# A change to a kernel

A Trainium2 kernel in raw Bass. Each change is traced through the code before it is run; then its result is given, and at the end why.

## The inputs

From the reference program:

~~~python
D_MODEL = 1024
BATCH = 1
SEQ = 256
DEPTH = 1
PLE_DIM = 256
HEAD_DIM = 64
NSA_HEADS = 8
NSA_KV_GROUPS = 2
NSA_GROUP_SIZE = NSA_HEADS // NSA_KV_GROUPS
NSA_CMP_LEN = 32
NSA_CMP_STRIDE = 16
NSA_SLC_BLOCK = 64
NSA_SLC_TOPK = 16
NSA_LOCAL_BLOCKS = 2
NSA_WINDOW = 512
DSA_HEADS = 8
IDX_HEADS = 8
IDX_DIM = 32
DSA_TOPK_MAX = 256
Q_BLOCK = 128
REL_BUCKETS = 32
REL_MAX_EXACT = 16
REL_MAX_DIST = 128
N_EXPERTS = 32
TOP_K = 4
D_FF = 1024
SWIGLU_LIMIT = 7.0
SWIGLU_ALPHA = 1.702
MOE_ROWS = 256
EPS = 1e-6
NEG_INF = -1e30
NSA_W = NSA_HEADS * HEAD_DIM
DSA_W = DSA_HEADS * HEAD_DIM
IN_SPLITS = (NSA_W, 6 * NSA_KV_GROUPS * HEAD_DIM, 3 * NSA_HEADS, DSA_W, DSA_W, DSA_W,
             IDX_HEADS * IDX_DIM, IDX_DIM, IDX_HEADS, D_MODEL, D_MODEL)
D_IN = sum(IN_SPLITS)
kernel_name = "hybrid_nsa_dsa_moe_block"
_drawn_inputs = setup_inputs
def setup_inputs(seed: int = 0) -> dict:
    key = jax.random.key(seed)
    ks = jax.random.split(key, 32)
    f32 = jnp.float32
    def nrm(k, shape, fan_in):
        return jax.random.normal(k, shape, f32) * (fan_in ** -0.5)
    def gain(k, shape):
        return 1.0 + 0.1 * jax.random.normal(k, shape, f32)
    L, dh = DEPTH, HEAD_DIM
    return {
        "x": jax.random.normal(ks[0], (BATCH, SEQ, D_MODEL), f32),
        "p": jax.random.normal(ks[1], (DEPTH, BATCH, SEQ, PLE_DIM), f32),
        "w_in": nrm(ks[2], (L, D_MODEL, D_IN), D_MODEL),
        "g_mix": gain(ks[3], (L, D_MODEL)),
        "g_q_nsa": gain(ks[4], (L, dh)),
        "g_k_nsa": gain(ks[5], (L, dh)),
        "g_q_dsa": gain(ks[6], (L, dh)),
        "g_k_dsa": gain(ks[7], (L, dh)),
        "pe_ck": 0.5 * jax.random.normal(ks[8], (L, NSA_CMP_LEN, dh), f32),
        "w_ck1": nrm(ks[9], (L, NSA_CMP_LEN, dh, dh), NSA_CMP_LEN * dh),
        "w_ck2": nrm(ks[10], (L, dh, dh), dh),
        "pe_cv": 0.5 * jax.random.normal(ks[11], (L, NSA_CMP_LEN, dh), f32),
        "w_cv1": nrm(ks[12], (L, NSA_CMP_LEN, dh, dh), NSA_CMP_LEN * dh),
        "w_cv2": nrm(ks[13], (L, dh, dh), dh),
        "w_branch_a": nrm(ks[14], (L, NSA_W, D_MODEL), NSA_W),
        "w_branch_b": nrm(ks[15], (L, DSA_W, D_MODEL), DSA_W),
        "w_out": nrm(ks[16], (L, D_MODEL, D_MODEL), D_MODEL),
        "rel_bias": 0.5 * jax.random.normal(ks[17], (REL_BUCKETS, NSA_HEADS + DSA_HEADS), f32),
        "g_ffn": gain(ks[18], (L, D_MODEL)),
        "w_router": nrm(ks[19], (L, D_MODEL, N_EXPERTS), D_MODEL),
        "b_router": 0.01 * jax.random.normal(ks[20], (L, N_EXPERTS), f32),
        "w_e1": nrm(ks[21], (L, N_EXPERTS, D_MODEL, 2 * D_FF), D_MODEL),
        "b_e1": 0.01 * jax.random.normal(ks[22], (L, N_EXPERTS, 2 * D_FF), f32),
        "w_e2": nrm(ks[23], (L, N_EXPERTS, D_FF, D_MODEL), D_FF),
        "b_e2": 0.01 * jax.random.normal(ks[24], (L, N_EXPERTS, D_MODEL), f32),
        "g_ple": gain(ks[25], (L, D_MODEL)),
        "w_ple": nrm(ks[26], (L, PLE_DIM, D_MODEL), PLE_DIM),
        "w_ple_gate": nrm(ks[27], (L, D_MODEL, D_MODEL), D_MODEL),
    }
def setup_inputs(seed=0):
    import zlib
    import numpy as np
    out = dict(_drawn_inputs(seed))
    spreads = {}
    factors = {'b_router': 2.967, 'b_e1': 8.0, 'b_e2': 8.0, 'g_ple': 3.34}
    for name, (base, spread) in spreads.items():
        noise = np.random.default_rng([zlib.crc32(name.encode()), seed]).standard_normal(out[name].shape)
        drawn = base * np.exp(spread * noise) if base else spread * noise
        out[name] = __import__('jax').numpy.asarray(drawn.astype(out[name].dtype))
    for name, factor in factors.items():
        out[name] = (out[name] * factor).astype(out[name].dtype)
    return out
~~~

## The kernel

This version passes the check below. Parts that the changes do not touch are left out, as marked.

~~~python
import math
from contextlib import ExitStack
import numpy as np
import concourse.bass as bass
from concourse import mybir
F32 = mybir.dt.float32
BF16 = mybir.dt.bfloat16
I32 = mybir.dt.int32
ALU = mybir.AluOpType
ACT = mybir.ActivationFunctionType
AX = mybir.AxisListType
P = 128
SEQ, DM = 256, 1024
TT = SEQ // P
KT = DM // P
DH, HEADS, GROUPS, HPG = 64, 8, 2, 4
CMP_LEN, CMP_STRIDE = 32, 16
NCMP = (SEQ - CMP_LEN) // CMP_STRIDE + 1
CMP_SEEN = [(P * (t + 1) - CMP_LEN) // CMP_STRIDE + 1 for t in range(TT)]
IH, ID = 8, 32
KEEP = 64
BUCKETS, MAX_EXACT, MAX_DIST = 32, 16, 128
NE, TOPK, DFF = 32, 4, 1024
LIMIT, ALPHA = 7.0, 1.702
EPS = 1e-6
NEG = -1e30
BLOCKED, TAKEN = -3e38, -3.4e38
PLE = 256
SLOTS = 64
ROUNDS = SEQ // SLOTS
PIECES = 6
PLE_AFTER = 12
NS = 9
PLE_AT = PLE_AFTER * PIECES
REST_SLOTS = [0, 1, 2, 3, 6, 7]
UP = 4
RUN = 2
RUN2 = 4
O_NQ, O_KV, O_NG, O_DQ, O_DK, O_DV, O_IQ, O_IK, O_IW, O_GA = 0, 512, 1280, 1304, 1816, 2328, 2840, 3096, 3128, 3136
ZW = O_GA
CHUNKS = [(O_IQ, O_GA - O_IQ), (O_DQ, 512), (O_DK, 512), (O_NQ, 512), (O_KV, 512), (O_KV + 512, O_DQ - O_KV - 512),
          (O_DV, 512), (O_GA, 512), (O_GA + 512, 512), (O_GA + 1024, 512), (O_GA + 1536, 512)]
NZ = len(CHUNKS)
C_IX, C_DQ, C_DK, C_NQ, C_N1, C_N2, C_DV, C_G = range(8)
ORDER = ["T:G", "T:X0", "T:X1", "T:X2", "T:X3", "Z0", "ER", "Z1", "T:IX0", "T:IX1", "Z2", "I", "T:DQ0", "T:DQ1", "Z3",
         "T:DK0", "T:DK1", "Z4", "T:NQ0", "T:NQ1", "Z5", "Z6", "T:K0", "T:K1", "T:R0", "T:R1", "T:PE"]
UNITS = [("dsa", t, j) for t in (0, 1) for j in range(4)] + [(b, t, j) for t in (0, 1) for j in range(4) for b in ("slc", "win")]
NU = len(UNITS)
STEPS = NU + 4
STAGE_AT = {1: "HID", 5: "CMPKV", 7: "T:KC", 8: "T:CS"}
HIDDEN_AT, KEYS_AT, NORMED_AT, C_SOFT = 3, 5, 6, 9
C_AFTER = 8
TJOBS = [x for x in ORDER if x.startswith("T:")]
for _u in range(STEPS):
    if STAGE_AT.get(_u, "").startswith("T:"):
        TJOBS.append(STAGE_AT[_u])
    if 3 <= _u < NU + 3:
        TJOBS += [f"U{_u - 3}"] + (["T:C0", "T:C1"] if _u - 3 == C_AFTER else [])
NT = len(TJOBS)
LATE = [(c, t, k) for c in range(C_G, NZ) for t in range(TT) for k in range(KT)]
LATE_OF = []
for _u in range(STEPS):
    _n = 3 if _u < 16 else 1 if _u < NU else 2
    LATE_OF.append(LATE[:_n])
    LATE = LATE[_n:]
assert not LATE
WBUF = [0, 1, 2, 0, 1, 2, 0, 1, 0, 2, 3]
NITEM = 16
GATED = [(0, 0, 512), (0, 512, 512), (1, 0, 512), (1, 512, 256), (1, 768, 256)]
def item_of(u):
    return u if u < 8 else 8 + (u - 8) // 2
def block_kernel(nc, io, out):
    ctx = ExitStack()
    with ctx:
        def sb(name, words):
            return ctx.enter_context(nc.sbuf_tensor(name, [P, words], F32))
        def sem(name):
            return ctx.enter_context(nc.semaphore(name))
# ... lines 79 to 85 left out
        ps = [ctx.enter_context(nc.psum_tensor(f"ps{b}", [P, 512], F32)) for b in range(8)]
        class Take:
            def __init__(self, t, at=0):
                self.t, self.at = t, at
            def __call__(self, *shape, parts=P, dt=F32):
                n = int(np.prod(shape))
                words = n if dt != BF16 else (n + 1) // 2
# ... lines 93 to 102 left out
        def bc(ap, n):
            return ap.unsqueeze(len(ap.shape)).to_broadcast(list(ap.shape) + [n])
        def bm(ap, n):
            s = list(ap.shape)
            return ap.unsqueeze(1).to_broadcast([s[0], n] + s[1:])
# ... lines 108 to 123 left out
        S = m(TT, SLOTS, dt=BF16)
# ... lines 125 to 137 left out
        PT = w(2, 4, P)
# ... lines 139 to 167 left out
        L = ring[:, 22528:24576].rearrange("p (b h s) -> p b h s", b=4, h=2)
        hTv = hT[:, :].rearrange("p (k t) -> p k t", k=KT)
        x = xres[:, :].rearrange("p (t d) -> p t d", t=TT)
        gates = gat[:, :].rearrange("p (t n) -> p t n", t=TT)
        oTv = oT[:, :].rearrange("p (m j t) -> p m j t", m=2, j=4)
        wa = wbuf[:, 0:4096].rearrange("p (j n) -> p j n", j=4)
        wb = wbuf[:, 4096:8192].rearrange("p (j n) -> p j n", j=4)
        wo = wbuf[:, 8192:16384].rearrange("p (k n) -> p k n", k=KT)
        merged, mtmp = xn, sq
# ... lines 177 to 196 left out
        ERW = 384
        er_dram = nc.dram_tensor("rel_rows", [16, ERW], F32).ap()
        er_rep = nc.dram_tensor("rel_rows_repeated", [16, P, ERW], F32).ap()
# ... lines 200 to 204 left out
        gates_ready, zeroed, x_sq, x_rs, t_ps, t_ev, z_ps, z_ev = (
            sem(n) for n in ("gates_ready", "zeroed", "x_sq", "x_rs", "t_ps", "t_ev", "z_ps", "z_ev"))
# ... lines 207 to 215 left out
        pr_ps, pr_used, mg_ready, wo_ps, x2_ready, f_sq, f_rs = (
            sem(n) for n in ("pr_ps", "pr_used", "mg_ready", "wo_ps", "x2_ready", "f_sq", "f_rs"))
# ... lines 218 to 220 left out
        dve_ch, pool_ch, act_ch = sem("dve_chain"), sem("pool_chain"), sem("act_chain")
        class Chain:
            def __init__(self, eng, s):
                self.eng, self.s, self.n = eng, s, 0
            def __call__(self, ins):
                self.n += 1
                ins.then_inc(self.s, 1)
                self.eng.wait_ge(self.s, self.n)
        NORMS = [("dq", O_DQ, 8, 2, DH ** -0.5), ("dk", O_DK, 8, 3, 1.0), ("nq", O_NQ, 8, 0, DH ** -0.5),
                 ("ks", O_KV + 256, 2, 1, 1.0), ("kw", O_KV + 512, 2, 1, 1.0)]
        NORM_CHUNK = [C_DQ, C_DK, C_NQ, C_N1, C_N2]
        def expert_sems(tag):
            names = ("pieces_used", "s_ready", "sel_ready", "xe_ps", "xe_ready", "gc_ready", "lin_ready", "glu_ready", "sig_ready",
                     "act_ready", "at_ps", "at_ready", "wst_ps", "ws_ready", "wst_ready", "out_ready")
            return {n: sem(f"{n}_{tag}") for n in names}
# ... lines 236 to 240 left out
        def position(n):
            return n if n < PLE_AT else n + 1
        def place(g, j, i, late):
            at = PIECES * j + i + late
            first_uses = 1 - (late and at % NS == PLE_AT % NS)
            return at % NS, g * 32 + 16 * (at // NS + first_uses)
        def load(eng, e, i, at, signal):
            if i < UP:
                eng.dma_start(slots[at].rearrange("p (r n) -> p r n", r=RUN), w1[e, i]).then_inc(signal, 16)
            else:
                eng.dma_start(slots[at].rearrange("p (r n) -> p r n", r=RUN2), w2[e, i - UP]).then_inc(signal, 16)
        def load_first(eng, n):
            eng_slot = position(n) % NS
            load(eng, n // PIECES, n % PIECES, eng_slot, piece[eng_slot])
        def rows_of(k):
            at = (k // RUN) * RUN * P + k % RUN
            return slice(at, at + RUN * P - RUN + 1, RUN)
# ... lines 258 to 261 left out
            def gather(start=False):
                for k in range(KT):
                    if start and k % 4 == 0:
                        te.wait_ge(hp_ready, 3 + k // 4)
                    for t in range(TT):
                        for q in range(3):
                            l = mm(O[:, k * SLOTS:(k + 1) * SLOTS], hp[:, q, t, rows_of(k)], S[:, t, :],
                                   start=t == 0 and q == 0, stop=t == TT - 1 and q == 2)
                l.then_inc(s["xe_ps"], 1)
            def scatter(start=False):
                for t in range(TT):
                    for n in range(2):
                        h = slice(n * SLOTS, (n + 1) * SLOTS)
                        l = mm(ps[4 + 2 * t + n][:, :], wST[h, t * P:(t + 1) * P], oe[h, :], start=start, stop=False, skip_group_check=True)
                return l
# ... lines 277 to 326 left out
                def three(g, late, start=False):
                    for j in range(3):
                        visit(g * 3 + j, lambda i: place(g, j, i, late), start=start and j == 0)
# ... lines 330 to 362 left out
        def ple_act(sc):
            sc.wait_ge(pt_ps, 1)
            nc.scalar.copy(pT, ps[3][:, :].rearrange("p (k t) -> p k t", k=2)).then_inc(pt_ev, 1)
            for i in range(4):
                sc.wait_ge(pl_ps, i + 1)
                nc.scalar.copy(pl[:, i // 2, (i % 2) * 512:(i % 2 + 1) * 512], ps[(0, 1, 3, 0)[i]][:, :]).then_inc(pl_ev, 1)
# ... lines 369 to 373 left out
            def visit(it):
                sc.wait_ge(s["gc_ready"], it + 1)
                nc.scalar.activation(sg, gc, ACT.Sigmoid, scale=ALPHA).then_inc(s["sig_ready"], 1)
                sc.wait_ge(s["wst_ps"], it + (1 + a["pre"]))
                nc.scalar.copy(wST, ps[3][:, 0:TT * P]).then_inc(s["wst_ready"], 1)
                sc.wait_ge(s["at_ps"], it + 1)
                nc.scalar.copy(actT.rearrange("p j t -> p (j t)"), ps[3][:, :]).then_inc(s["at_ready"], 1)
                sc.wait_ge(s["pieces_used"], it * PIECES + PIECES)
                nc.scalar.copy(oe, ps[2][:, :]).then_inc(s["out_ready"], 1)
# ... lines 383 to 391 left out
        def expert_dve(ve, a):
            s, col, d = a["s"], a["col"], nc.vector
            i1 = iota1[:, 0, :]
            def one_hot(c):
                for t in range(TT):
                    l = d.tensor_scalar(S[:, t, :], i1, rank[:, t, c], None, ALU.is_equal)
                l.then_inc(s["s_ready"], 1)
            def pick(e):
                d.tensor_copy(sel, idmod[0:96, e].to_broadcast([96, SLOTS])).then_inc(s["sel_ready"], 1)
            def take_rows():
                d.tensor_tensor(xeT, ps[2][:, :].rearrange("p (k c) -> p k c", k=KT), bc(gT[:, 16:24], SLOTS), ALU.mult).then_inc(s["xe_ready"], 1)
# ... lines 403 to 413 left out
            with ve.Fori(0, a["visits"]) as it:
# ... lines 415 to 423 left out
                ve.wait_ge(s["lin_ready"], it + 1)
                d.scalar_tensor_tensor(lin, lin, 1.0, gc, ALU.add, ALU.mult).then_inc(s["glu_ready"], 1)
                ve.wait_ge(s["glu_ready"], it + 1)
                ve.wait_ge(s["sig_ready"], it + 1)
# ... lines 428 to 433 left out
        def largest(eng):
            eng.wait_ge(ranks_taken, 1)
            return eng.value_load(cmaxi[0:1, 0:1], min_val=0, max_val=SEQ)
        with nc.Block() as block:
            @block.sync
            def _(sp):
                sp.dma_start(x[:, :, :], io["x"][0].rearrange("(t p) d -> p t d", p=P)).then_inc(ld_x, 16)
                w_in = io["w_in"][0].rearrange("(k p) n -> p k n", p=P)
                for c, (o, n) in enumerate(CHUNKS):
# ... lines 443 to 445 left out
                    if before:
                        sp.wait_ge(z_ps, 2 * (before[-1] + 1))
                    if WBUF[c] == 3:
                        sp.wait_ge(h_ps, 1)
# ... lines 450 to 463 left out
                    if c == 2:
                        for a, name in enumerate(("w_ck1", "w_cv1")):
                            sp.dma_start(wck1[:, a], io[name][0].rearrange("(l q) d e -> (q d) l e", q=2)).then_inc(ld_ck, 16)
                sp.wait_ge(z_ps, 2 * (NZ - 2))
                for g in range(2):
                    sp.dma_start(wa[g * DH:(g + 1) * DH], io["w_branch_a"][0].rearrange("(g j d) n -> g d j n", g=2, j=4)[g]).then_inc(ld_wab, 16)
                sp.dma_start(wb[:, :, :], io["w_branch_b"][0].rearrange("(j p) n -> p j n", p=P)).then_inc(ld_wab, 16)
                sp.wait_ge(z_ps, 2 * NZ)
                sp.dma_start(wo[:, :, :], io["w_out"][0].rearrange("(k p) n -> p k n", p=P)).then_inc(ld_wo, 16)
                sp.wait_ge(o_ev, NITEM)
                for n in range(5):
# ... lines 475 to 515 left out
            def _(pool):
# ... lines 517 to 528 left out
                def rsqrt(dst, src, scale, done):
                    ch(g.tensor_scalar(dst, src, scale, EPS, ALU.mult, ALU.add))
                    n = src.shape
                    e = half[0:n[0], 0:int(np.prod(n[1:]))]
                    if len(n) == 3:
                        e = e.rearrange("p (a b) -> p a b", a=n[1])
                    g.tensor_tensor(dst, dst, e, ALU.pow).then_inc(done, 1)
# ... lines 536 to 560 left out
                pool.wait_ge(selm_ready, 2)
                pool.wait_ge(t_ps, TJOBS.index("T:R1") + 1)
                for u in range(8):
                    _, t, j = UNITS[u]
# ... lines 565 to 568 left out
                    g.tensor_tensor(Bd[u % 2][:, :, 0:n], bias[:, 8 + 2 * j:10 + 2 * j, o:o + n], bm(selm[:, t, 0:n], 2),
                                    ALU.add).then_inc(bd_ready, 1)
                    if u == 7:
                        pool.wait_ge(n_var, 6)
# ... lines 573 to 582 left out
                pool.wait_ge(p_sq, 1)
                g.tensor_scalar(rs, ssx, 1.0 / DM, EPS, ALU.mult, ALU.add).then_inc(p_rs, 1)
                pool.wait_ge(p_rs, 1)
                g.tensor_tensor(rs, rs, half[:, 0:2], ALU.pow).then_inc(p_rs, 1)
            @block.scalar
            def _(sc):
# ... lines 589 to 593 left out
                sc.dma_start(gffn, io["g_ffn"][0].rearrange("(q c) -> q c", c=RUN * P)).then_inc(ld_const, 16)
                def tjob(name):
                    n = TJOBS.index(name)
                    b = ps[4 + n % 2]
                    sc.wait_ge(t_ps, n + 1)
                    t = int(name[-1]) if name[-1].isdigit() else 0
                    tc = slice(t * P, (t + 1) * P)
                    kind = name[2:].rstrip("0123456789")
                    if kind == "G":
                        a.copy(gT, b[:, 0:24]).then_inc(t_ev, 1)
                        sc.wait_ge(t_ev, n + 1)
                    elif kind == "X":
                        for i in range(2):
                            k = 2 * t + i
                            l = a.activation(hTv[:, k, :], b[:, i * SEQ:(i + 1) * SEQ], ACT.Copy, scale=gT[:, k:k + 1])
                        l.then_inc(t_ev, 1)
                    elif kind == "IX":
                        sc.wait_ge(zeroed, 2)
                        a.copy(iqT[:, :, tc], b[:, 0:2 * P].rearrange("p (a t) -> p a t", a=2))
                        for i in range(4):
                            l = a.copy(ikZ[32 * i:32 * i + 32, i, tc], b[32 * i:32 * i + 32, 2 * P:3 * P])
                        l.then_inc(t_ev, 1)
                    elif kind in ("DQ", "NQ"):
                        q = qdT if kind == "DQ" else qaT
                        a.copy(q[:, :, tc], b[:, :].rearrange("p (j t) -> p j t", j=4)).then_inc(t_ev, 1)
                    elif kind == "DK":
                        v4 = b[:, :].rearrange("p (j t) -> p j t", j=4)
                        a.copy(kZd[0:DH, :, 0, tc], v4[0:DH])
                        a.copy(kZd[DH:P, :, 1, tc], v4[DH:P]).then_inc(t_ev, 1)
                    elif kind == "K":
                        for i, kz in enumerate((kZs, kZw)):
                            for g in range(2):
                                l = a.copy(kz[g * DH:(g + 1) * DH, g, tc], b[g * DH:(g + 1) * DH, i * P:(i + 1) * P])
                        l.then_inc(t_ev, 1)
                    elif kind == "R":
                        a.copy(rawT[:, :, :, tc], b[:, :].rearrange("p (a g t) -> p a g t", a=2, g=2)).then_inc(t_ev, 1)
                    elif kind == "PE":
                        a.copy(peT, b[:, 0:32].rearrange("p (a l) -> p a l", a=2)).then_inc(t_ev, 1)
                    elif kind == "KC":
                        for g in range(2):
                            l = a.copy(kcZ[g * DH:(g + 1) * DH, g, 0:NCMP], b[g * DH:(g + 1) * DH, 0:NCMP])
                        l.then_inc(t_ev, 1)
                    elif kind == "CS":
                        a.copy(csb, b[:, 0:2 * P].rearrange("p (t n) -> p t n", t=TT)).then_inc(t_ev, 1)
                    elif kind == "C":
                        a.copy(PcT[:, t], b[:, 0:2 * P].rearrange("p (a t) -> p a t", a=2)).then_inc(t_ev, 1)
                def stage_act(stage):
                    if stage.startswith("T:"):
                        tjob(stage)
                    elif stage == "HID":
                        sc.wait_ge(h_ps, 1)
                        a.activation(hsg, ps[7][0:DH, 0:60].rearrange("p (a n) -> p a n", a=2), ACT.Exp, scale=-1.0).then_inc(h_exp, 1)
                    elif stage == "CMPKV":
                        sc.wait_ge(kc_copied, 1)
                        sc.wait_ge(zeroed, 1)
                        for g in range(2):
                            for j in range(4):
                                l = a.copy(V4[32 * j:32 * j + 32, g, j, :], ps[6][32 * j:32 * j + 32, (2 + g) * DH:(3 + g) * DH])
                        l.then_inc(v4_ready, 1)
                for stage in ORDER:
                    if stage.startswith("T:"):
                        tjob(stage)
                    elif stage == "ER":
                        sc.wait_ge(er_ps, 1)
                        a.copy(erow, ps[6][0:16, 0:384]).then_inc(er_sb, 1)
                    elif stage[0] == "Z":
                        c = int(stage[1:])
                        o, n = CHUNKS[c]
                        for t in range(TT):
                            sc.wait_ge(z_ps, 2 * c + t + 1)
                            src = ps[2 * (c % 2) + t][:, 0:n]
                            if c == 0 and t == 0:
                                sc.wait_ge(x_rs, 1)
                            a.activation(z[:, t, o:o + n], src, ACT.Copy, scale=rs[:, t:t + 1]).then_inc(z_ev, 1)
                        if c == C_N2:
                            sc.wait_ge(z_ev, 2 * c + 2)
                            a.activation(gsig, z[:, :, O_NG:O_NG + 24], ACT.Sigmoid)
                    elif stage == "I":
                        for i in range(6):
                            sc.wait_ge(i_ps, i + 1)
                            if i >= 2:
                                sc.wait_ge(i_used, i - 1)
                            a.activation(rl[:, i % 2, :], ps[7 - i % 2][:, :], ACT.Relu).then_inc(i_rl, 1)
                def exps(u):
                    n = P * (UNITS[u][1] + 1)
                    sc.wait_ge(s_log, u + 1)
                    for h in range(2):
                        l = a.activation(L[:, u % 4, h, 0:n], L[:, u % 4, h, 0:n], ACT.Exp, bias=nmx[:, u % 4, h:h + 1], accum_out=ssum[:, u % 4, h:h + 1])
                    l.then_inc(s_exp, 1)
                def evac_p(u):
                    nb = UNITS[u][1] + 1
                    n = TJOBS.index(f"U{u}")
                    sc.wait_ge(t_ps, n + 1)
                    if u >= 2:
                        sc.wait_ge(o_ps, u - 1)
                    a.copy(PT[:, u % 2, 0:2 * nb, :], ps[4 + n % 2][:, 0:2 * nb * P].rearrange("p (a t) -> p a t", t=P)).then_inc(t_ev, 1)
                def evac_o(u):
                    if u >= 8 and (u - 8) % 2 == 0:
                        return
                    i = item_of(u)
                    kind, t, j = UNITS[u]
                    sc.wait_ge(o_ps, u + 1)
                    a.copy(oTv[:, 1 if i < 8 else 0, j, t * P:(t + 1) * P], ps[6 + i % 2][:, 0:P]).then_inc(o_ev, 1)
                def late_copies(u):
                    for c, t, k in LATE_OF[u]:
                        if k == KT - 1:
                            o = CHUNKS[c][0] - O_GA
                            sc.wait_ge(st_er, 16)
                            sc.wait_ge(z_ps, 2 * c + t + 1)
                            a.activation(gates[:, t, o:o + 512], ps[t][:, :], ACT.Copy, scale=rs[:, t:t + 1]).then_inc(z_ev, 1)
                for u in range(STEPS):
                    if u < NU:
# ... lines 706 to 722 left out
                late_copies(STEPS - 1)
                sc.wait_ge(z_ev, 2 * NZ)
                for t in range(TT):
                    a.activation(gates[:, t, :], gates[:, t, :], ACT.Sigmoid).then_inc(gates_ready, 1)
                def merged_copy(n):
                    k = NT + n
                    sc.wait_ge(t_ps, k + 1)
                    t, k0 = n // 2, 4 * (n % 2)
                    a.copy(hTv[:, k0:k0 + 4, t * P:(t + 1) * P], ps[4 + k % 2][:, :].rearrange("p (k t) -> p k t", k=4)).then_inc(t_ev, 1)
                def x_copy(n):
                    k = NT + 4 + n
                    sc.wait_ge(t_ps, k + 1)
                    if n == 0:
                        sc.wait_ge(wo_ps, 2)
                    t, k0 = n // 2, 4 * (n % 2)
                    a.copy(xT[t][:, k0:k0 + 4, :], ps[4 + k % 2][:, :].rearrange("p (k t) -> p k t", k=4)).then_inc(t_ev, 1)
                def hi(t):
                    sc.wait_ge(f_rs, t + 1)
                    for n in range(2):
                        c = slice(n * 512, (n + 1) * 512)
                        a.activation(hp[:, 0, t, c], x[:, t, c], ACT.Copy, scale=rs[:, t:t + 1]).then_inc(h0_ready, 1)
                def mid(t):
                    for n in range(2):
                        sc.wait_ge(xr_ready, 2 * t + n + 1)
                        c = slice(n * 512, (n + 1) * 512)
                        a.copy(hp[:, 1, t, c], xr[t][:, c]).then_inc(h0_ready, 1)
# ... lines 749 to 783 left out
            def _(ve):
# ... lines 785 to 793 left out
                def norm_sq(n):
                    _, o, h, _, _ = NORMS[n]
                    ve.wait_ge(z_ev, 2 * (NORM_CHUNK[n] + 1))
                    src = z[:, :, o:o + h * DH]
                    ch(d.tensor_tensor(sq[:, :, 0:h * DH], src, src, ALU.mult))
                    d.tensor_reduce(r16[:, :, 0:h], sq[:, :, 0:h * DH].rearrange("p t (h e) -> p t h e", h=h), AX.X, ALU.add).then_inc(n_var, 1)
                def norm_mul(n, at):
                    name, o, h, g, s = NORMS[n]
# ... lines 802 to 818 left out
                def ch_sig(l):
                    qn_n[0] += 1
                    l.then_inc(qn_ready, 1)
                    ve.wait_ge(qn_ready, qn_n[0])
                qn_n = [0]
                ve.wait_ge(z_ev, 2)
                for t in range(TT):
                    d.tensor_copy(qn[:, t, 0:P].rearrange("p (r e) -> p r e", r=4), bm(z[:, t, O_IK:O_IK + ID], 4))
# ... lines 827 to 848 left out
                def topk(t):
                    ve.wait_ge(score_cut, t + 1)
                    n = P * (t + 1)
                    for r in range(KEEP // 8):
                        ch(d.max(m8, score[:, t, 0:n]))
                        ch(d.match_replace(score[:, t, 0:n], m8, score[:, t, 0:n], TAKEN))
                    d.tensor_scalar(selm[:, t, 0:n], score[:, t, 0:n], (BLOCKED + TAKEN) / 2, NEG, ALU.is_gt, ALU.mult).then_inc(selm_ready, 1)
                topk(0)
                norm_sq(2)
                ve.wait_ge(t_ps, TJOBS.index("T:DK1") + 1)
                norm_mul(2, 0)
                topk(1)
                norm_sq(3)
                ve.wait_ge(t_ps, TJOBS.index("T:NQ1") + 1)
                norm_mul(3, 0)
                norm_sq(4)
# ... lines 865 to 868 left out
                l.then_inc(dup_ready, 1)
                ve.wait_ge(t_ev, TJOBS.index("T:PE") + 1)
                for kv in range(2):
                    for q in range(2):
# ... lines 873 to 878 left out
                def mark(ins):
                    ch.n += 1
                    ins.then_inc(dve_ch, 1)
                    return ch.n
# ... lines 883 to 898 left out
                def compressed_end():
                    lv = [cL[:, t, :, 0:CMP_SEEN[t]] for t in range(TT)]
                    ve.wait_ge(c_exp, 2)
                    for t in range(TT):
                        l = mark(d.tensor_reduce(cst[:, t, 2, :], lv[t], AX.X, ALU.add))
                    ve.wait_ge(dve_ch, l)
                    ch(d.tensor_scalar(cst[:, :, 2, :], cst[:, :, 2, :], 1e-30, None, ALU.max))
                    ch(d.reciprocal(cst[:, :, 3, :], cst[:, :, 2, :]))
                    ch(d.tensor_tensor(cst[:, :, 3, :], cst[:, :, 3, :], gsig[:, :, 0:24:3], ALU.mult))
                    for t in range(TT):
                        d.tensor_tensor(P32[:, t, :, 0:CMP_SEEN[t]], lv[t], bc(cst[:, t, 3, :], CMP_SEEN[t]), ALU.mult).then_inc(c_ready, 1)
                ve.wait_ge(ld_bias, 16)
                for u in range(NU + 2):
# ... lines 912 to 957 left out
                    if u == KEYS_AT:
# ... lines 959 to 961 left out
                        kc = kcs[0:NCMP]
                        ch(d.tensor_tensor(kcq[0:NCMP], kc, kc, ALU.mult))
                        d.tensor_reduce(ckr[0:NCMP, 2:4], kcq[0:NCMP], AX.X, ALU.add).then_inc(n_var, 1)
                    if u == NORMED_AT:
                        ve.wait_ge(n_rs, 6)
                        ch(d.tensor_tensor(kcq[0:NCMP], kc, bc(ckr[0:NCMP, 0:2], DH), ALU.mult))
                        d.tensor_tensor(kcs[0:NCMP], kcq[0:NCMP], bm(gqk[0:NCMP, 1, :], 2), ALU.mult).then_inc(kcn_ready, 1)
                    if u == C_SOFT:
                        compressed()
                    if u == C_SOFT + 1:
                        compressed_end()
                for i in range(4):
                    t, n = i // 2, (i % 2) * 512
                    ve.wait_ge(pr_ps, i + 1)
                    ve.wait_ge(gates_ready, t + 1)
                    ch(d.tensor_tensor(mtmp[:, 0, :], ps[2 * (i % 2)][:, :], gates[:, t, n:n + 512], ALU.mult))
                    ch(d.tensor_tensor(mtmp[:, 1, :], ps[2 * (i % 2) + 1][:, :], gates[:, t, DM + n:DM + n + 512], ALU.mult))
                    d.tensor_tensor(merged[:, t, n:n + 512], mtmp[:, 0, :], mtmp[:, 1, :], ALU.add).then_inc(pr_used, 1)
                    ve.wait_ge(pr_used, i + 1)
                ve.wait_ge(ld_b1, 48)
                d.tensor_copy(b1p, b1f).then_inc(b1_sub, 1)
                ve.wait_ge(b1_sub, 1)
                def b1_rest(i, rows):
                    if i:
                        ve.wait_ge(b1_cast, i)
                    d.tensor_tensor(b1f[rows], b1f[rows], b1p[rows], ALU.subtract).then_inc(b1_sub, 1)
                b1_rest(0, slice(0, 2 * NE))
                ve.wait_ge(ld_route, 32)
                d.tensor_tensor(wr, wr, bc(gT[:, 16:24], NE), ALU.mult).then_inc(wr_ready, 1)
                def add(i):
                    t, c = i // 2, slice((i % 2) * 512, (i % 2 + 1) * 512)
                    ve.wait_ge(wo_ps, i + 1)
                    d.tensor_tensor(x[:, t, c], ps[i][:, :], x[:, t, c], ALU.add).then_inc(x2_ready, 1)
                def square(i):
                    t, c = i // 2, slice((i % 2) * 512, (i % 2 + 1) * 512)
                    ve.wait_ge(x2_ready, i + 1)
                    l = d.tensor_tensor_reduce(out=xr[t][:, c], in0=x[:, t, c], in1=x[:, t, c], scale=1.0 / DM,
                                               scalar=EPS if i % 2 == 0 else sm2[:, t, 0:1],
                                               op0=ALU.mult, op1=ALU.add, accum_out=sm2[:, t, 0:1] if i % 2 == 0 else ssx[:, t:t + 1])
                    if i % 2 == 0:
                        ch(l)
                    else:
                        l.then_inc(f_sq, 1)
                def remainder(t, n):
                    c = slice(n * 512, (n + 1) * 512)
                    ve.wait_ge(h0_ready, 4 * t + n + 1)
                    d.scalar_tensor_tensor(xr[t][:, c], x[:, t, c], rs[:, t:t + 1], hp[:, 0, t, c], ALU.mult, ALU.subtract).then_inc(xr_ready, 1)
                def last_part(t, n):
                    c = slice(n * 512, (n + 1) * 512)
                    ve.wait_ge(h0_ready, 4 * t + 2 + n + 1)
                    d.tensor_tensor(hp[:, 2, t, c], xr[t][:, c], hp[:, 1, t, c], ALU.subtract).then_inc(hp_ready, 1)
                def choose(t):
                    ve.wait_ge(rt_ps, t + 1)
                    ch(d.scalar_tensor_tensor(lg[:, t, :], ps[6 + t][:, 0:NE], rs[:, t:t + 1], br, ALU.mult, ALU.add))
                    ch(d.max(top8[:, t, :], lg[:, t, :]))
                    ch(d.memset(top8[:, t, TOPK:8], -TAKEN))
                    ch(d.match_replace(lgx[:, t, :], top8[:, t, :], lg[:, t, :], TAKEN))
                    d.tensor_scalar(Mb[:, t, :], lgx[:, t, :], (BLOCKED + TAKEN) / 2, None, ALU.is_lt).then_inc(m_ready, 1)
# ... lines 1020 to 1068 left out
                def add_y(i):
                    t, n = i // 2, (i % 2) * 512
                    d.tensor_tensor(x[:, t, n:n + 512], x[:, t, n:n + 512], ps[4 + i][:, :], ALU.add).then_inc(x3_ready, 1)
                def gained(t):
                    ve.wait_ge(p_ps, 2 * t + 2)
                    d.tensor_tensor(x3T[:, 4:KT, t * P:(t + 1) * P], ps[2 * t + 1][:, :].rearrange("p (k t) -> p k t", k=4),
                                    bc(gT[:, 12:16], P), ALU.mult).then_inc(p_dve, 1)
# ... lines 1076 to 1086 left out
                for i, (t, n, w_) in enumerate(GATED):
                    ve.wait_ge(g_sig, i + 1)
                    d.tensor_tensor(sgate[:, i % 2, 0:w_], sgate[:, i % 2, 0:w_], pl[:, t, n:n + w_], ALU.mult).then_inc(g_used, 1)
                    ve.wait_ge(g_used, i + 1)
                    d.tensor_tensor(x[:, t, n:n + w_], x[:, t, n:n + w_], sgate[:, i % 2, 0:w_], ALU.add).then_inc(o_ready, 1)
            @block.tensor
            def _(te):
                mm, tr = nc.tensor.matmul, nc.tensor.transpose
                te.wait_ge(ld_const, 16 * 4)
                def tbank(n):
                    if n >= 2:
                        te.wait_ge(t_ev, n - 1)
                    return ps[4 + n % 2]
                def tjob(name):
                    n = TJOBS.index(name)
                    b = tbank(n)
                    t = int(name[-1]) if name[-1].isdigit() else 0
                    kind = name[2:].rstrip("0123456789")
                    if kind == "G":
                        tr(b[:, 0:16], grow, ident[0:16, 0:16])
                        for r in range(RUN):
                            l = tr(b[:, 16 + r:24:RUN], gffn[:, r:RUN * P:RUN], ident[0:KT // RUN, 0:KT // RUN])
                    elif kind == "X":
                        te.wait_ge(ld_x, 16)
                        for i in range(2):
                            for q in range(TT):
                                l = tr(b[:, i * SEQ + q * P:i * SEQ + (q + 1) * P], x[:, q, (2 * t + i) * P:(2 * t + i + 1) * P], ident)
                    elif kind == "IX":
                        te.wait_ge(ikrep_ready, 1)
                        for i in range(2):
                            tr(b[:, i * P:(i + 1) * P], z[:, t, O_IQ + i * P:O_IQ + (i + 1) * P], ident)
                        l = tr(b[:, 2 * P:3 * P], qn[:, t, 0:P], ident)
                    elif kind in ("DQ", "DK", "NQ"):
                        te.wait_ge(qn_ready, {"DQ": 1, "DK": 2, "NQ": 3}[kind])
                        for j in range(4):
                            l = tr(b[:, j * P:(j + 1) * P], qn[:, t, j * P:(j + 1) * P], ident)
                    elif kind == "K":
                        te.wait_ge(qn_ready, 5)
                        tr(b[:, 0:P], qn[:, t, 0:P], ident)
                        l = tr(b[:, P:2 * P], qn[:, t, P:2 * P], ident)
                    elif kind == "R":
                        te.wait_ge(dup_ready, 1)
                        for i in range(4):
                            l = tr(b[:, i * P:(i + 1) * P], sq[:, t, i * P:(i + 1) * P], ident)
                    elif kind == "PE":
                        te.wait_ge(ld_small, 16 * 8)
                        for i in range(2):
                            l = tr(b[:, i * 16:(i + 1) * 16], pe_in[:, i, :], ident[0:16, 0:16])
                    elif kind == "KC":
                        te.wait_ge(kcn_ready, 1)
                        l = tr(b[:, 0:NCMP], kcs[0:NCMP].rearrange("c g d -> c (g d)"), ident[0:NCMP, 0:NCMP])
                    elif kind == "CS":
                        te.wait_ge(t_ev, TJOBS.index("T:KC") + 1)
                        te.wait_ge(v4_ready, 1)
                        for q in range(TT):
                            for j in range(4):
                                l = mm(b[:, q * P + j * 32:q * P + (j + 1) * 32], qaT[:, j, q * P:(q + 1) * P],
                                       kcZ.rearrange("p g c -> p (g c)"), start=True, stop=True)
                    elif kind == "C":
                        te.wait_ge(c_ready, t + 1)
                        for g in range(2):
                            l = tr(b[:, g * P:(g + 1) * P], P32[:, t, 4 * g:4 * g + 4, :].rearrange("p j c -> p (j c)"), ident)
                    l.then_inc(t_ps, 1)
                for stage in ORDER:
                    if stage.startswith("T:"):
                        tjob(stage)
                    elif stage[0] == "Z":
                        c = int(stage[1:])
                        o, n = CHUNKS[c]
                        te.wait_ge(ld_w[WBUF[c]], 16 * WBUF[0:c + 1].count(WBUF[c]))
                        te.wait_ge(t_ev, 5)
                        if c >= 2:
                            te.wait_ge(z_ev, 2 * (c - 1))
                        wv = wbuf[:, WBUF[c] * 4096:WBUF[c] * 4096 + KT * n].rearrange("p (k n) -> p k n", k=KT)
                        for t in range(TT):
                            for k in range(KT):
                                l = mm(ps[2 * (c % 2) + t][:, 0:n], hTv[:, k, t * P:(t + 1) * P], wv[:, k, :], start=k == 0, stop=k == KT - 1)
                            l.then_inc(z_ps, 1)
                    elif stage == "ER":
                        te.wait_ge(ld_tab, 48)
                        mm(ps[6][0:16, 0:384], tab, onehot, start=True, stop=True).then_inc(er_ps, 1)
                    elif stage == "I":
                        te.wait_ge(t_ev, TJOBS.index("T:IX1") + 1)
                        for i in range(6):
                            if i == 1:
                                te.wait_ge(er_sb, 1)
                            if i >= 2:
                                te.wait_ge(i_rl, i - 1)
                            if i < 4:
                                lhs, rhs = iqT[:, i // 2, P:2 * P], ikZ[:, 2 * (i % 2):2 * (i % 2) + 2, :]
                            else:
                                lhs, rhs = iqT[:, i - 4, 0:P], ikZ[:, :, 0:P]
                            mm(ps[7 - i % 2][:, :], lhs, rhs, start=True, stop=True).then_inc(i_ps, 1)
                def stage_pe(stage):
                    if stage.startswith("T:"):
                        tjob(stage)
                    elif stage == "HID":
                        te.wait_ge(ld_ck, 32)
                        te.wait_ge(zb_ready, 1)
# ... lines 1186 to 1198 left out
                def scores(u):
                    kind, t, j = UNITS[u]
                    n = P * (t + 1)
                    if u < 2:
                        te.wait_ge(z_ev, 2 * (C_G - 1))
                    else:
                        te.wait_ge(s_log, u - 1)
                    q, k = {"dsa": (qdT, kZd[:, j]), "slc": (qaT, kZs), "win": (qaT, kZw)}[kind]
                    mm(ps[2 + u % 2][:, 0:2 * n], q[:, j, t * P:(t + 1) * P], k[:, :, 0:n], start=True, stop=True).then_inc(s_ps, 1)
                def flip(u):
                    t = UNITS[u][1]
                    b = tbank(TJOBS.index(f"U{u}"))
                    te.wait_ge(s_prob, u + 1)
                    for h in range(2):
                        for s in range(t + 1):
                            l = tr(b[:, (h * (t + 1) + s) * P:(h * (t + 1) + s + 1) * P], L[:, u % 4, h, s * P:(s + 1) * P], ident)
                    l.then_inc(t_ps, 1)
                def values(u):
                    kind, t, j = UNITS[u]
                    i = item_of(u)
                    te.wait_ge(t_ev, TJOBS.index(f"U{u}") + 1)
                    if i >= 2:
                        te.wait_ge(o_ev, i - 1)
                    if u == 2:
                        te.wait_ge(kc_copied, 1)
                        te.wait_ge(v4_ready, 1)
                    dst = [ps[6 + i % 2][h * DH:(h + 1) * DH, 0:P] for h in range(2)]
                    if kind == "slc":
                        for h in range(2):
                            mm(dst[h], V4[:, h, j, :], PcT[:, t, h, :], start=True, stop=False)
                    for s_ in range(t + 1):
                        for h in range(2):
                            o = {"dsa": O_DV + (2 * j + h) * DH, "slc": O_KV + 3 * P + h * DH, "win": O_KV + 5 * P + h * DH}[kind]
                            l = mm(dst[h], z[:, s_, o:o + DH], PT[:, u % 2, h * (t + 1) + s_, :], start=kind == "dsa" and s_ == 0,
                                   stop=kind != "slc" and s_ == t)
                    l.then_inc(o_ps, 1)
                def late(c, t, k):
                    if t == 0 and k == 0:
                        te.wait_ge(ld_w[WBUF[c]], 16 * WBUF[0:c + 1].count(WBUF[c]))
                    if k == 0:
                        te.wait_ge(z_ev, 2 * c + t - 1)
                    l = mm(ps[t][:, :], hTv[:, k, t * P:(t + 1) * P],
                           wbuf[:, WBUF[c] * 4096 + k * 512:WBUF[c] * 4096 + (k + 1) * 512], start=k == 0, stop=k == KT - 1)
                    if k == KT - 1:
                        l.then_inc(z_ps, 1)
                for u in range(STEPS):
                    if u < NU:
                        scores(u)
                    if u in STAGE_AT:
                        stage_pe(STAGE_AT[u])
                    if 3 <= u < NU + 3:
                        flip(u - 3)
                        if u - 3 == C_AFTER:
                            tjob("T:C0")
                            tjob("T:C1")
                    for step in LATE_OF[u]:
                        late(*step)
                    if u >= 4:
                        values(u - 4)
                te.wait_ge(ld_wab, 48)
                te.wait_ge(o_ev, NITEM)
                te.wait_ge(z_ev, 2 * NZ)
                def branch(i):
                    t, n = i // 2, (i % 2) * 512
                    if i >= 2:
                        te.wait_ge(pr_used, i - 1)
                    for m_ in range(2):
                        for j in range(4):
                            l = mm(ps[2 * (i % 2) + m_][:, :], oTv[:, m_, j, t * P:(t + 1) * P], (wa, wb)[m_][:, j, n:n + 512], start=j == 0, stop=j == 3)
                    l.then_inc(pr_ps, 1)
                def half_rows(src, n, at, cols):
                    b = tbank(NT + at)
                    t, k0 = n // 2, 4 * (n % 2)
                    for i in range(4):
                        l = tr(b[:, i * P:(i + 1) * P], src[:, t, cols(k0 + i)], ident)
                    l.then_inc(t_ps, 1)
                def merged_rows(n):
                    te.wait_ge(pr_used, n + 1)
                    half_rows(merged, n, n, lambda k: slice(k * P, (k + 1) * P))
                def w_out(i, ks=range(KT)):
                    t, n = i // 2, (i % 2) * 512
                    if ks[0] == 0:
                        te.wait_ge(t_ev, NT + 2 * t + 2)
                        te.wait_ge(pr_used, 3 + t)
                    for k in ks:
                        l = mm(ps[i][:, :], hTv[:, k, t * P:(t + 1) * P], wo[:, k, n:n + 512], start=k == 0, stop=k == KT - 1)
                    if ks[-1] == KT - 1:
                        l.then_inc(wo_ps, 1)
                def x_rows(n):
                    te.wait_ge(x2_ready, n + 1)
                    half_rows(x, n, 4 + n, rows_of)
                def router(t, ks):
                    te.wait_ge(t_ev, NT + 4 + 2 * t + (ks[-1] // 4 + 1))
                    for k in ks:
                        l = mm(ps[6 + t][:, 0:NE], xT[t][:, k, :], wr[:, k, :], start=k == 0, stop=k == KT - 1)
                    if ks[-1] == KT - 1:
                        l.then_inc(rt_ps, 1)
                branch(0)
                branch(1)
                branch(2)
                merged_rows(0)
# ... lines 1300 to 1322 left out
                mm(rk[:, 0:2 * NE], tri_ones[:, 0, :], Mb.rearrange("p t e -> p (t e)"), start=True, stop=False, skip_group_check=True)
                mm(rk[:, NE:2 * NE], tri_ones[:, 1, :], Mb[:, 0, :], start=False, stop=True, skip_group_check=True).then_inc(rk_ps, 1)
                for t in range(TT):
                    l = mm(ps[6][:, P:P + NE], tri_ones[:, 1, :], Mb[:, t, :], start=t == 0, stop=t == TT - 1)
                l.then_inc(rk_ps, 1)
                n_max = expert_pe(te, first)
                with te.If(n_max > SLOTS):
                    expert_pe(te, rest)
                def x3_rows(t, m_):
                    te.wait_ge(x3_ready, 2 * t + m_ + 1)
                    for k in range(4):
                        l = tr(ps[2 * t + m_][:, k * P:(k + 1) * P], x[:, t, (4 * m_ + k) * P:(4 * m_ + k + 1) * P], ident)
                    l.then_inc(p_ps, 1)
                def gate(i):
                    t, n, w_ = GATED[i]
                    if i == 4:
                        te.wait_ge(g_sig, 1)
                    for k in range(KT):
                        if k % 4 == 0:
                            te.wait_ge((p_act, p_dve)[k // 4], t + 1)
                        l = mm(ps[4 + i % 4][:, 0:w_], x3T[:, k, t * P:(t + 1) * P], wple_g[k // 4][:, k % 4, n:n + w_], start=k == 0, stop=k == KT - 1)
                    l.then_inc(g_ps, 1)
# ... lines 1345 to 1371 left out
INS = ["x", "p", "w_in", "g_mix", "g_q_nsa", "g_k_nsa", "g_q_dsa", "g_k_dsa", "pe_ck", "w_ck1", "w_ck2", "pe_cv", "w_cv1", "w_cv2",
       "w_branch_a", "w_branch_b", "w_out", "rel_bias", "g_ffn", "w_router", "b_router", "w_e1", "b_e1", "w_e2", "b_e2", "g_ple",
       "w_ple", "w_ple_gate"]
def kernel(**inputs):
    import concourse.bacc as bacc
    from concourse.bass_utils import run_bass_kernel_spmd
    nc = bacc.Bacc("TRN2", target_bir_lowering=False, num_devices=1)
    arrays = {n: np.ascontiguousarray(inputs[n]) for n in INS}
    arrays.update(constants())
    io = {n: nc.dram_tensor(f"in_{n}", a.shape, mybir.dt.from_np(a.dtype), kind="ExternalInput").ap() for n, a in arrays.items()}
    out = nc.dram_tensor("out_0", (1, SEQ, DM), F32, kind="ExternalOutput").ap()
    block_kernel(nc, io, out)
    r = run_bass_kernel_spmd(nc, [{f"in_{n}": a for n, a in arrays.items()}], core_ids=[0])
    return r.results[0]["out_0"]
~~~

## The check

Each version is built for the chip and then run in the instruction-level simulator with its race detector on. The run must end, and the outputs must be finite and agree with the reference within bounds. A version can fail by a data race, a semaphore race, a deadlock, NaN or inf, wrong values, a read of memory that it has not written, or a refusal by the build. The simulator fills memory that was never written with NaN and refuses most reads of bytes that still belong to an earlier tile. The race detector takes semaphore waits and drains, with what follows from them, as order. Queue order serves between TensorE's matmuls and transposes, except in the row-tile case below; on another engine it does not order a compute instruction's write after an earlier compute instruction's read, whatever the distance. It also counts as data races, when nothing orders them, two engines on one PSUM bank and 32-partition quadrant, reads included; two matmuls from different row tiles of one tiling mode into one bank and quadrant; and two Pool instructions in which different Q7 cores both read or both write the same 16 partitions, the cores being counted from each operand's start partition. A wait on an engine's compute instruction covers its earlier compute instructions. Most reads of SBUF or PSUM bytes last written under another tensor's name are refused, padding included.

## Change 1, to the kernel above

~~~diff
--- before.py
+++ after.py
@@ -43,13 +43,19 @@
 NZ = len(CHUNKS)
 C_IX, C_DQ, C_DK, C_NQ, C_N1, C_N2, C_DV, C_G = range(8)
 ORDER = ["T:G", "T:X0", "T:X1", "T:X2", "T:X3", "Z0", "ER", "Z1", "T:IX0", "T:IX1", "Z2", "I", "T:DQ0", "T:DQ1", "Z3",
-         "T:DK0", "T:DK1", "Z4", "T:NQ0", "T:NQ1", "Z5", "Z6", "T:K0", "T:K1", "T:R0", "T:R1", "T:PE"]
+         "T:DK0", "T:DK1", "Z4", "T:NQ0", "T:NQ1", "Z5", "Z6 0 0:8", "T:K0", "T:K1", "Z6 1 0:4", "T:R0", "T:R1", "T:PE", "Z6 1 4:8"]
 UNITS = [("dsa", t, j) for t in (0, 1) for j in range(4)] + [(b, t, j) for t in (0, 1) for j in range(4) for b in ("slc", "win")]
 NU = len(UNITS)
 STEPS = NU + 4
 STAGE_AT = {1: "HID", 5: "CMPKV", 7: "T:KC", 8: "T:CS"}
 HIDDEN_AT, KEYS_AT, NORMED_AT, C_SOFT = 3, 5, 6, 9
 C_AFTER = 8
+def product(stage):
+    c, *part = stage[1:].split()
+    if not part:
+        return int(c), [(t, range(KT)) for t in range(TT)]
+    lo, hi = (int(k) for k in part[1].split(":"))
+    return int(c), [(int(part[0]), range(lo, hi))]
 TJOBS = [x for x in ORDER if x.startswith("T:")]
 for _u in range(STEPS):
     if STAGE_AT.get(_u, "").startswith("T:"):
@@ -657,9 +663,9 @@
                         sc.wait_ge(er_ps, 1)
                         a.copy(erow, ps[6][0:16, 0:384]).then_inc(er_sb, 1)
                     elif stage[0] == "Z":
-                        c = int(stage[1:])
+                        c, parts = product(stage)
                         o, n = CHUNKS[c]
-                        for t in range(TT):
+                        for t in [t for t, ks in parts if ks[-1] == KT - 1]:
                             sc.wait_ge(z_ps, 2 * c + t + 1)
                             src = ps[2 * (c % 2) + t][:, 0:n]
                             if c == 0 and t == 0:
@@ -974,8 +980,8 @@
                     t, n = i // 2, (i % 2) * 512
                     ve.wait_ge(pr_ps, i + 1)
                     ve.wait_ge(gates_ready, t + 1)
-                    ch(d.tensor_tensor(mtmp[:, 0, :], ps[2 * (i % 2)][:, :], gates[:, t, n:n + 512], ALU.mult))
-                    ch(d.tensor_tensor(mtmp[:, 1, :], ps[2 * (i % 2) + 1][:, :], gates[:, t, DM + n:DM + n + 512], ALU.mult))
+                    ch(d.tensor_tensor(mtmp[:, 0, :], ps[2 - 2 * (i % 2)][:, :], gates[:, t, n:n + 512], ALU.mult))
+                    ch(d.tensor_tensor(mtmp[:, 1, :], ps[3 - 2 * (i % 2)][:, :], gates[:, t, DM + n:DM + n + 512], ALU.mult))
                     d.tensor_tensor(merged[:, t, n:n + 512], mtmp[:, 0, :], mtmp[:, 1, :], ALU.add).then_inc(pr_used, 1)
                     ve.wait_ge(pr_used, i + 1)
                 ve.wait_ge(ld_b1, 48)
@@ -1151,17 +1157,18 @@
                     if stage.startswith("T:"):
                         tjob(stage)
                     elif stage[0] == "Z":
-                        c = int(stage[1:])
+                        c, parts = product(stage)
                         o, n = CHUNKS[c]
                         te.wait_ge(ld_w[WBUF[c]], 16 * WBUF[0:c + 1].count(WBUF[c]))
                         te.wait_ge(t_ev, 5)
                         if c >= 2:
                             te.wait_ge(z_ev, 2 * (c - 1))
                         wv = wbuf[:, WBUF[c] * 4096:WBUF[c] * 4096 + KT * n].rearrange("p (k n) -> p k n", k=KT)
-                        for t in range(TT):
-                            for k in range(KT):
+                        for t, ks in parts:
+                            for k in ks:
                                 l = mm(ps[2 * (c % 2) + t][:, 0:n], hTv[:, k, t * P:(t + 1) * P], wv[:, k, :], start=k == 0, stop=k == KT - 1)
-                            l.then_inc(z_ps, 1)
+                            if ks[-1] == KT - 1:
+                                l.then_inc(z_ps, 1)
                     elif stage == "ER":
                         te.wait_ge(ld_tab, 48)
                         mm(ps[6][0:16, 0:384], tab, onehot, start=True, stop=True).then_inc(er_ps, 1)
@@ -1250,21 +1257,23 @@
                         flip(u - 3)
                         if u - 3 == C_AFTER:
                             tjob("T:C0")
-                            tjob("T:C1")
                     for step in LATE_OF[u]:
                         late(*step)
+                    if u - 3 == C_AFTER:
+                        tjob("T:C1")
                     if u >= 4:
                         values(u - 4)
                 te.wait_ge(ld_wab, 48)
                 te.wait_ge(o_ev, NITEM)
-                te.wait_ge(z_ev, 2 * NZ)
                 def branch(i):
                     t, n = i // 2, (i % 2) * 512
+                    if i == 1:
+                        te.wait_ge(z_ev, 2 * NZ)
                     if i >= 2:
                         te.wait_ge(pr_used, i - 1)
                     for m_ in range(2):
                         for j in range(4):
-                            l = mm(ps[2 * (i % 2) + m_][:, :], oTv[:, m_, j, t * P:(t + 1) * P], (wa, wb)[m_][:, j, n:n + 512], start=j == 0, stop=j == 3)
+                            l = mm(ps[2 - 2 * (i % 2) + m_][:, :], oTv[:, m_, j, t * P:(t + 1) * P], (wa, wb)[m_][:, j, n:n + 512], start=j == 0, stop=j == 3)
                     l.then_inc(pr_ps, 1)
                 def half_rows(src, n, at, cols):
                     b = tbank(NT + at)
~~~

### Trace

1. The hunks, in order.
   - `ORDER`: `"Z6"` becomes `"Z6 0 0:8"`, `"Z6 1 0:4"` and `"Z6 1 4:8"`, with T jobs between. `product` parses them.
   - ACT Z stage: copies only the t whose last k is 7. Touches `ps[0]`/`ps[1]`, `z_ps`, `z_ev`.
   - DVE merge: banks for i become `ps[2 - 2 * (i % 2)]` and `ps[3 - 2 * (i % 2)]`.
   - PE Z stage: loops over `parts`; `z_ps` only after k=7.
   - PE steps: `tjob("T:C1")` moves behind the late products of step 11.
   - `branch`: `z_ev >= 22` moves to i == 1, and its banks swap like the DVE's.

2. Parsing. `"Z0"` gives c=0, part=[] and both t with range(8). `"Z6 0 0:8"` gives c=6, [(0, range(0,8))]; `"Z6 1 0:4"` gives [(1, range(0,4))]; `"Z6 1 4:8"` gives [(1, range(4,8))]. The sequence of T: names is unchanged, so every `TJOBS` index and bank parity stands.

3. Z6 on PE. Its banks are `ps[0]` and `ps[1]`. It waits `z_ev >= 10`, so chunk 4's copies out of these banks are done. Part one ends with `z_ps`=13. Part two starts `ps[1]` with start at k=0 and signals nothing, as ks[-1]=3. Transposes then go to `ps[4]`/`ps[5]`; the Trainium skill's PSUM page confines a first_mm clear to its own bank and quadrants, so `ps[1]`'s partial sum survives. Part three adds k=4..7 with start False and makes `z_ps`=14.

4. Z6 on ACT. Part one waits 13 and copies `ps[0]`, `z_ev`=13. Part two copies nothing. Part three waits 14 and copies `ps[1]`, `z_ev`=14. Can the interleaving form a cycle? T:K0 to T:PE depend on `qn_ready` 5, `dup_ready` and `ld_small`. The printed norms wait on `z_ev` at most 12 (chunk 5), and the raw keys and values lie in chunk 4. The producer of `dup_ready` and the issue of the `ld_small` loads are partly left out; nothing printed ties them to `z_ev` 14 or `z_ps` 14.

5. Later users of Z6. `late(7,0,0)` waits `z_ev >= 13`, which is exactly the `ps[0]` copy; `late(7,1,0)` waits 14, the `ps[1]` copy. `scores(0)` waits 12, for chunk 5 in `ps[2]`/`ps[3]`. `values(0)` reads z at O_DV after `t_ev` of U0, an ACT increment behind both Z6 copies. The reload of weight slot 0 for chunk 8 follows `z_ps >= 14`, so part three's weights are intact.

6. Pool now passes `t_ps` of T:R1, and DVE passes `t_ev` of T:PE, before part three ends. Could their next writes hit its operands? `hTv` stays live for all late products and slot 0 is protected by `z_ps` 14, so neither can be scratch there. The carve-up lines are left out, but both operands remain accounted for.

7. T:C1's move. Late has 3 products per step, so u=11 takes indices 33, 34, 35: group 4 (c=9, t=0), k=1,2,3. There is no k=0 wait and no k=7 signal, so no `z_ev` cycle can arise. T:C1 still takes the next bank after T:C0 and waits `c_ready >= 2`; the order of `t_ps` is the same. `values(7)` still follows. This hunk is sound.

8. `branch(0)` now writes `ps[2]` and `ps[3]` without `z_ev` 22. Their last users are scores 22 and 23. `o_ev >= NITEM` needs values(23), after flip(23), `s_prob`, `s_exp` and `s_log`, hence after DVE's score reads. The late banks `ps[0]`/`ps[1]` are first touched by `branch(1)`, which waits `z_ev >= 22`, all gate copies. Both ends are ordered.

9. Branch rotation by hand, PE and DVE agreeing:
   - i=0: banks 2,3
   - i=1: banks 0,1
   - i=2: banks 2,3, after `pr_used >= 1`
   - i=3: banks 0,1, after `pr_used >= 2`

   Each reuse waits for DVE's read two trips earlier, so the rotation itself holds.

10. Who takes the banks next? `w_out(i)` writes `ps[i]`, unchanged, under `te.wait_ge(t_ev, NT + 2 * t + 2)` and `te.wait_ge(pr_used, 3 + t)`. For t=0 that means `ps[0]` and `ps[1]` after `pr_used >= 3`. Before, the last branch in those banks was i=2, whose DVE reads end with `pr_used`=3, so the value fitted. Now i=3 is their last user, with reads ending at `pr_used`=4.

11. Does the other wait supply the missing order? For t=0, `t_ev >= NT + 2` means merged halves 0 and 1 were copied; `merged_rows(1)` needs only `pr_used >= 2`. Neither covers DVE's `mtmp` products for i=3, which read `ps[0]` and `ps[1]`. With 3 reached, DVE can be reading `ps[0]` for i=3 while PE starts `w_out(0)` there. By `w_out`'s own waits alone the same holds for `ps[1]` under `w_out(1)`. The PSUM page makes a TensorE write beside a VectorE read of one bank and quadrant a collision.

12. The PE call order after `merged_rows(0)` is left out. If `branch(3)` precedes `w_out(0)`, the fault is as in step 11, unless `merged_rows(3)`, which waits `pr_used >= 4`, also precedes it. The separate value `3 + t` and the `ks` splitting of `w_out` point to t=0 work being issued before that point. If instead `w_out(0)` came before `branch(3)`, the latter would overwrite the bank before DVE's `add(0)`, since DVE finishes its merge loop first. For `w_out(2)` and `w_out(3)`, banks 2,3 with `pr_used >= 4` are well covered.

13. Weighing: the Z6 split, the T:C1 move and the delayed `z_ev` wait all close. The one open place is the bank swap against the unchanged `w_out` wait, one count short of `branch(3)`'s readers. The forecast is a race on `ps[0]` between `w_out(0)` and DVE's i=3 read. The residual doubt is the unseen call order, which could hide it behind `merged_rows(3)`.

Verdict before the run: it fails with a data race (chance of passing: 12 in 100).

### Result

The version failed with a data race.

~~~text
PsumBankConflict: PSUM bank conflict (core 0): DVE READ(ps0) and the earlier PE WRITE(ps0) both use PSUM bank 0, partitions 0-31, and nothing orders them: the earlier instruction is PE instruction #531 and engine DVE is only synchronized with PE instructions through #519.
Prior Instruction I-2853 :  PE Matmult out=[dt.float32@ps0_set:[[512, 128], [1, 512]]] in=[dt.float32@wbuf_set+15360:[[16384, 128], [1, 512]], dt.float32@hT_set+1792:[[2048, 128], [1, 128]]] start_tensor_calc=False stop_tensor_calc=True tile_size=(128, 128) tile_position=(0, 0)  update:S[wo_ps]++1
Current Instruction I-1792 : DVE TensorTensor wait:S[gates_ready]>=2 out=[dt.float32@ring_set+21504:[[24576, 128], [1, 512]]] in=[dt.float32@ps0_set:[[512, 128], [1, 512]], dt.float32@gat_set+2560:[[4096, 128], [1, 512]]] op=AluOpType.mult  update:S[dve_chain]++1
~~~

## Trying a fix

Steps 10 and 11 found this. PE #531 is `w_out(0)`'s k=7 matmul, raising `wo_ps`; the DVE read, with `gat_set+2560`, is i=3. Its `pr_ps` wait reaches only #519, so `branch(3)` precedes `w_out(0)`, which must wait for `pr_used` 4.

~~~diff
--- before.py
+++ after.py
@@ -1289,5 +1289,5 @@
                     if ks[0] == 0:
                         te.wait_ge(t_ev, NT + 2 * t + 2)
-                        te.wait_ge(pr_used, 3 + t)
+                        te.wait_ge(pr_used, 4)
                     for k in ks:
                         l = mm(ps[i][:, :], hTv[:, k, t * P:(t + 1) * P], wo[:, k, n:n + 512], start=k == 0, stop=k == KT - 1)
~~~

With `pr_used` at 4, every DVE read of the branch banks precedes any `w_out` write, so `ps[0]` and `ps[1]` are both covered. The wait cannot form a cycle with `branch(3)`, which the message places before `w_out(0)`; DVE's i=3 merge otherwise needs only `gates_ready` 2. The early `branch(0)` and the Z6 split stay. The remaining risk is a later fault hidden by this one in left-out lines, which seems small. Chance of passing: 91 in 100.

The patched version passed the check.

The run confirms that `pr_used` 4 orders the i=3 reads before `w_out(0)` and `w_out(1)`, and that this wait forms no cycle; the patched version was not run on a chip. It cures the fault. Both banks are last read at i=3, so the wait asks for little more than those reads: `pr_used` 4 also takes in DVE's closing add, which reads no bank. It gives up the overlap of `w_out(0)` with DVE's i=3 merge, and keeps the rest of change 1.

## Why change 1 failed

The Trainium skill's PSUM page gives the rule: a TensorE write and a VectorE read of one bank and quadrant need an order between them. Before the change `branch(2)` was the last user of banks 0 and 1, so `pr_used` 3 was enough. A chip would be harmed: an overlap is a collision with wrong reads, and if the write finishes first, DVE multiplies `w_out`'s product by the gates (not run on a chip).

The trace in hindsight. Steps 10 and 11 decided it and hold for `w_out(0)` on `ps[0]`. Step 12 rested on the left-out call order, and the message settles that. If `w_out(0)` had preceded `branch(3)`, DVE's wait on `pr_ps` 4 would have covered it; if `merged_rows(3)` had stood between, its own wait on `pr_used` 4 would have supplied the missing order. The exposure on `ps[1]` through `w_out(1)`, named in step 11, was no second race: `merged_rows(3)`, with its own wait on `pr_used` 4, precedes `w_out(1)`. Steps 4 and 6 leaned partly on left-out lines (the `dup_ready` producer, the buffer carve-up). The patched version keeps the Z6 split, the T:C1 move and the later `z_ev` wait, so those doubts close for the checker.

To carry over. When a change permutes the PSUM banks of a rotating loop, find the last trip that uses each bank and compare its reader's semaphore count with the wait of the next phase that writes the bank.
